# A change to a kernel

A Trainium2 kernel in Tile. Each change is traced through the code before it is run; then its result is given, and at the end why.

## The inputs

From the reference program:

~~~python
D_MODEL = 1024
BATCH = 1
SEQ = 256
DEPTH = 4
N_MIXERS = 3
N_A = (DEPTH + 2) // 3
N_B = (DEPTH + 1) // 3
N_C = DEPTH // 3
CONV_KERNEL = 31
DA_HEADS = 8
DA_HEAD_DIM = 64
Q_BLOCK = 128
GMLP_FFN = 6 * D_MODEL
GMLP_HALF = GMLP_FFN // 2
GMLP_GROUPS = 4
CHUNK = 128
FFN_DIM = ((8 * D_MODEL // 3 + 127) // 128) * 128
FFN_CONV = 3
ALPHA = (2 * DEPTH) ** 0.25
BETA = (8 * DEPTH) ** -0.25
LN_EPS = 1e-5
RMS_EPS = 1e-5
kernel_name = "hybrid_conv_diffattn_gmlp_deepnorm"
_first_inputs = setup_inputs
_narrow_inputs = setup_inputs
~~~

The reference program's inputs, by name, type and shape:

~~~text
x: float32 [1, 256, 1024]
a_w_in: float32 [2, 1024, 2048]
a_b_in: float32 [2, 2048]
a_w_dw: float32 [2, 31, 1024]
a_b_dw: float32 [2, 1024]
a_ln_g: float32 [2, 1024]
a_ln_b: float32 [2, 1024]
a_w_out: float32 [2, 1024, 1024]
a_b_out: float32 [2, 1024]
b_w_qkv: float32 [1, 1024, 3072]
b_lq1: float32 [1, 64]
b_lk1: float32 [1, 64]
b_lq2: float32 [1, 64]
b_lk2: float32 [1, 64]
b_subln_g: float32 [1, 128]
b_w_o: float32 [1, 1024, 1024]
c_w_in: float32 [1, 1024, 6144]
c_b_in: float32 [1, 6144]
c_ln_g: float32 [1, 3072]
c_ln_b: float32 [1, 3072]
c_w_s: float32 [1, 4, 128, 128]
c_b_s: float32 [1, 4, 128]
c_w_out: float32 [1, 3072, 1024]
c_b_out: float32 [1, 1024]
f_w_up: float32 [4, 1024, 5632]
f_b_up: float32 [4, 5632]
f_w_dw: float32 [4, 3, 5632]
f_b_dw: float32 [4, 5632]
f_w_down: float32 [4, 2816, 1024]
f_b_down: float32 [4, 1024]
ln_mix_g: float32 [4, 1024]
ln_mix_b: float32 [4, 1024]
ln_ffn_g: float32 [4, 1024]
ln_ffn_b: float32 [4, 1024]
~~~

## The kernel

This version passes the check below. Lines that stand in the diff are not repeated here, as marked.

~~~python
import math
from contextlib import ExitStack
import concourse.bass as bass
import concourse.tile as tile
from concourse import mybir
from concourse.masks import make_identity
from concourse._compat import with_exitstack
F32 = mybir.dt.float32
F32R = mybir.dt.float32r
BF16 = mybir.dt.bfloat16
AF = mybir.ActivationFunctionType
ALU = mybir.AluOpType
AX = mybir.AxisListType
P = 128
D = 1024
T = 256
KT = D // P
DEPTH = 4
F = 2816
NPAIR = F // 256
KW = 31
PAD = KW - 1
HEADS = 8
# ... lines 24 to 30 stand in the diff
    pe, dve, act, pool = nc.tensor, nc.vector, nc.scalar, nc.gpsimd
    const = ctx.enter_context(tc.tile_pool(name="const", bufs=1))
    wpool = ctx.enter_context(tc.tile_pool(name="wpool", bufs=4))
    vecs = ctx.enter_context(tc.tile_pool(name="vecs", bufs=1))
    small = ctx.enter_context(tc.tile_pool(name="small", bufs=8))
    accp = ctx.enter_context(tc.tile_pool(name="accp", bufs=1, space=bass.MemoryType.PSUM))
    mmp = ctx.enter_context(tc.tile_pool(name="mmp", bufs=4, space=bass.MemoryType.PSUM))
    ident = const.tile([P, P], F32, name="ident")
    make_identity(nc, ident)
    neghalf = const.tile([P, 1], F32, name="neghalf")
    pool.memset(neghalf, -0.5)
    def bank():
        return mmp.tile([P, 512], F32, name="mm", tag="mm")
    def acc_bank(t, h):
# ... lines 45 to 50 stand in the diff
        return raw
# ... lines 52 to 59 stand in the diff
    def unit_cols(w, c0, n=256, k0=0, kn=KT):
        return halves(load(cols(w, c0, n, k0, kn), kn, n), kn, n)
    def unit_rows(w, k0):
        return halves(load(w[k0 * P:(k0 + 2) * P, :].rearrange("(k p) n -> p k n", p=P), 2, D), 2, D)
    def split(dst_h, dst_l, raw):
        act.activation(out=dst_h, in_=raw, func=AF.Identity)
        dve.tensor_tensor(out=dst_l, in0=raw, in1=dst_h.bitcast(F32), op=ALU.subtract)
    def mm3(ps, lh, ll, rh, rl, start, stop):
        pe.matmul(out=ps, lhsT=lh, rhs=rh, start=start, stop=False)
        pe.matmul(out=ps, lhsT=lh, rhs=rl, start=False, stop=False)
        pe.matmul(out=ps, lhsT=ll, rhs=rh, start=False, stop=stop)
    def bcast(vec, n, name, pool_=None, bufs=None):
# ... lines 72 to 84 stand in the diff
    def rstd_of(var, eps, scale=1.0):
        ve = small.tile([P, 1], F32, name="ve")
        dve.tensor_scalar(out=ve, in0=var, scalar1=scale, scalar2=eps, op0=ALU.mult, op1=ALU.add)
        rs = small.tile([P, 1], F32, name="rs")
        pool.tensor_tensor(out=rs, in0=ve, in1=neghalf, op=ALU.pow)
        return rs
    def stats_of(chunks):
        st = small.tile([P, len(chunks), 6], F32, name="bnst", tag=f"bnst{len(chunks)}")
        for c, ap in enumerate(chunks):
            dve.bn_stats(out=st[:, c, :], in_=ap)
        mv = small.tile([P, 2], F32, name="mv")
        dve.bn_aggr(out=mv, in_=st)
        return mv, rstd_of(mv[:, 1:2], EPS)
    xa = [const.tile([P, D], F32, name=f"xa{t}") for t in range(2)]
# ... lines 99 to 127 stand in the diff
            s = slice(h * 512, (h + 1) * 512)
            dve.tensor_tensor(out=x[:, s], in0=acc[t][h], in1=x[:, s], op=ALU.add)
        mv, rs = stats_of([x[:, :512], x[:, 512:]])
# ... lines 131 to 149 stand in the diff
            for h in range(2):
# ... lines 151 to 169 stand in the diff
                hp = p.tile([P, T + 2], F32, name="hp", tag="hp", bufs=4)
                pool.memset(hp[:, 0:2], 0.0)
                act.activation(out=hp[:, 2:], in_=ps[:, :T], func=AF.Identity, bias=b_up[:, c:c + 1])
                act.activation(out=yy, in_=ps[:, :T].rearrange("p (t n) -> p t n", t=2), func=AF.Identity, scale=w2[:, c:c + 1], bias=cb[:, c:c + 1])
                for d, w_ in ((1, w1), (0, w0)):
                    dve.scalar_tensor_tensor(out=yy, in0=hp[:, d:d + T].rearrange("p (t n) -> p t n", t=2), scalar=w_[:, c:c + 1], in1=yy, op0=ALU.mult, op1=ALU.add)
            def up(pr):
                y = [p.tile([P, 2, 2, P], F32, name=f"y{s}", tag=f"y{s}") for s in range(2)]
                if pr == 0:
                    raws = [load(cols(wu, s * F), KT, 256) for s in range(2)]
                    bks = [[bank() for n in range(2)] for s in range(2)]
# ... lines 181 to 298 stand in the diff
                lk = bcast(ins["b_lk" + n][j], 64, "lk" + n, p, 1)
                dve.tensor_tensor(out=lq, in0=lq, in1=lk, op=ALU.mult)
                e = p.tile([P, 1], F32, name="le" + n, tag="le" + n, bufs=1)
                dve.reduce_sum(out=e, in_=lq, axis=AX.X)
                act.activation(out=e, in_=e, func=AF.Exp)
                es.append(e)
            nlam = p.tile([P, 1], F32, name="nlam", tag="nlam", bufs=1)
            dve.tensor_tensor(out=nlam, in0=es[0], in1=es[1], op=ALU.subtract)
            dve.tensor_scalar(out=nlam, in0=nlam, scalar1=lam_init, scalar2=-1.0, op0=ALU.add, op1=ALU.mult)
# ... lines 308 to 323 stand in the diff
            oh = p.tile([P, 2, HEADS, P], F32R, name="oh", tag="oh", bufs=1)
            ol = p.tile([P, 2, HEADS, P], F32R, name="ol", tag="ol", bufs=1)
            cnt = [0]
# ... lines 327 to 355 stand in the diff
                mx = small.tile([P, 2], F32, name="mx")
                dve.reduce_max(out=mx, in_=sv, axis=AX.X)
                dve.tensor_scalar(out=mx, in0=mx, scalar1=-0.125, scalar2=None, op0=ALU.mult)
                sm = small.tile([P, 2], F32, name="sm")
                for c in range(2):
                    act.activation(out=s[:, c, 0:nk], in_=s[:, c, 0:nk], func=AF.Exp, scale=0.125, bias=mx[:, c:c + 1], accum_out=sm[:, c:c + 1])
                rc = small.tile([P, 2], F32, name="rc")
                dve.reciprocal(out=rc, in_=sm)
                dve.tensor_tensor(out=rc[:, 1:2], in0=rc[:, 1:2], in1=nlam, op=ALU.mult)
# ... lines 365 to 377 stand in the diff
                sq = p.tile([P, P], F32, name="sq", tag="sq")
                ss = small.tile([P, 1], F32, name="ss")
# ... lines 380 to 441 stand in the diff
                for t in range(2):
                    mv, rs = mvs[t]
# ... lines 444 to 460 stand in the diff
                    for t in range(2):
                        pe.matmul(out=sv[:, (2 * t + n) * P:(2 * t + n + 1) * P], lhsT=v[t][:, c * P:(c + 1) * P], rhs=wsT[:, c // 6, :], start=True, stop=True)
                gi = pr // 3
                sb = p.tile([P, 4, P], F32, name="sb", tag="sb", bufs=1)
                dve.tensor_tensor(out=sb, in0=sv.rearrange("p (m t) -> p m t", t=P), in1=bs[:, gi:gi + 1, :].broadcast_to([P, 4, P]), op=ALU.add)
# ... lines 466 to 508 stand in the diff
        "f_w_up", "f_b_up", "f_w_dw", "f_b_dw", "f_w_down", "f_b_down",
        "ln_mix_g", "ln_mix_b", "ln_ffn_g", "ln_ffn_b"]
def kernel(**inputs):
    import numpy as _np
    import concourse.bacc as _bacc
    from concourse.bass_utils import run_bass_kernel_spmd as _run
    nc = _bacc.Bacc("TRN2", target_bir_lowering=False, num_devices=1)
    arrays, aps = {}, {}
    for name in _INS:
        a = _np.ascontiguousarray(inputs[name])
        arrays[f"in_{name}_dram"] = a
# ... lines 520 to 525 stand in the diff
~~~

## The check

Each version is built for the chip and then run in the instruction-level simulator with its race detector on. The run must end, and the outputs must be finite and agree with the reference within bounds. A version can fail by a data race, a semaphore race, a deadlock, NaN or inf, wrong values, a read of memory that it has not written, or a refusal by the build. The simulator fills memory that was never written with NaN and refuses most reads of bytes that still belong to an earlier tile. Tile gives a tile its slot at its first write; tiles of one tag take their slots in the order in which the code first writes them, while other ready work may be reordered; a deadlock over slots is found when the kernel is built. The race detector takes semaphore waits and drains, with what follows from them, as order. Queue order serves between TensorE's matmuls and transposes, except in the row-tile case below; on another engine it does not order a compute instruction's write after an earlier compute instruction's read, whatever the distance. It also counts as data races, when nothing orders them, two engines on one PSUM bank and 32-partition quadrant, reads included; two matmuls from different row tiles of one tiling mode into one bank and quadrant; and two Pool instructions in which different Q7 cores both read or both write the same 16 partitions, the cores being counted from each operand's start partition. A wait on an engine's compute instruction covers its earlier compute instructions. Most reads of SBUF or PSUM bytes last written under another tensor's name are refused, padding included.

## Change 1, to the kernel above

~~~diff
--- before.py
+++ after.py
@@ -24,7 +24,8 @@
 HALF = 3072
 ALPHA = (2 * DEPTH) ** 0.25
 EPS = 1e-5
-PE_TAPS = 8
+PE_TAPS = 10
+PE_TAPS_LAST = (10, 18)
 @with_exitstack
 def trunk(ctx: ExitStack, tc: tile.TileContext, ins, out):
     nc = tc.nc
@@ -45,6 +46,7 @@
         return accp.tile([P, 512], F32, name=f"acc{t}{h}", tag=f"acc{t}{h}")
     def accs():
         return [[acc_bank(t, h) for h in range(2)] for t in range(2)]
+    order = {}
     def load(src, a, b):
         raw = wpool.tile([P, a, b], F32, name="raw", tag="raw")
         nc.sync.dma_start(out=raw, in_=src)
@@ -52,8 +54,11 @@
     def halves(raw, a, b):
         hi = wpool.tile([P, a, b], F32R, name="whi", tag="whi")
         lo = wpool.tile([P, a, b], F32R, name="wlo", tag="wlo")
-        act.activation(out=hi, in_=raw, func=AF.Identity)
-        dve.tensor_tensor(out=lo, in0=raw, in1=hi.bitcast(F32), op=ALU.subtract)
+        with ExitStack() as st:
+            for ins_ in order.values():
+                st.enter_context(tc.issue_after(ins_))
+            act.activation(out=hi, in_=raw, func=AF.Identity)
+            dve.tensor_tensor(out=lo, in0=raw, in1=hi.bitcast(F32), op=ALU.subtract)
         return hi, lo
     def cols(w, c0, n=256, k0=0, kn=KT):
         return w[k0 * P:(k0 + kn) * P, c0:c0 + n].rearrange("(k p) n -> p k n", p=P)
@@ -72,13 +77,17 @@
         t = (pool_ or vecs).tile([P, n], F32, name=name, tag=name, bufs=bufs)
         nc.sync.dma_start(out=t, in_=vec.rearrange("(o n) -> o n", o=1).broadcast_to([P, n]))
         return t
-    def rows_to_cols(dst, srcs):
+    def load_rows(srcs):
+        tiles = []
+        for src in srcs:
+            t = vecs.tile([P, P], F32, name="prow", tag="prow", bufs=8)
+            nc.sync.dma_start(out=t[:src.shape[0], :], in_=src)
+            tiles.append((t, src.shape[0]))
+        return tiles
+    def to_cols(dst, tiles):
         n0 = 0
         ps = bank()
-        for src in srcs:
-            r = src.shape[0]
-            t = vecs.tile([P, P], F32, name="prow", tag="prow", bufs=2)
-            nc.sync.dma_start(out=t[:r, :], in_=src)
+        for t, r in tiles:
             pe.transpose(out=ps[:, n0:n0 + r], in_=t[:r, :], identity=ident[:r, :r])
             n0 += r
         dve.tensor_copy(dst[:, :n0], ps[:, :n0])
@@ -99,29 +108,25 @@
     xT = const.tile([P, 2, KT, P], F32, name="xT")
     xT_h = const.tile([P, 2, KT, P], F32R, name="xT_h")
     xT_l = const.tile([P, 2, KT, P], F32R, name="xT_l")
-    def to_channels(t, raw):
-        pss = []
+    def to_channels(t, lv):
         for q in range(2):
-            ps = bank()
+            ps = bank() if t == 0 else acc_bank(0, q)
             psv = ps.rearrange("p (k n) -> p k n", k=4)
             for k in range(4):
                 pe.transpose(out=psv[:, k, :], in_=xa[t][:, (4 * q + k) * P:(4 * q + k + 1) * P], identity=ident)
             sl = (slice(None), t, slice(4 * q, 4 * q + 4))
-            if raw:
-                if q:
-                    act.activation(out=xT[sl], in_=psv, func=AF.Identity)
-                else:
-                    dve.tensor_copy(xT[sl], psv)
-            pss.append((xT[sl] if raw else psv, xT_h[sl], xT_l[sl]))
-        return pss
-    def split_channels(pss):
-        for src, h, l in pss:
-            split(h, l, src)
-    def residual(t, nb):
-        if nb is None:
+            if q:
+                order["act"] = act.activation(out=xT[sl], in_=psv, func=AF.Identity).ins
+            else:
+                order["dve"] = dve.tensor_copy(xT[sl], psv).ins
+        if lv["halves"]:
+            for q in range(2):
+                sl = (slice(None), t, slice(4 * q, 4 * q + 4))
+                split(xT_h[sl], xT_l[sl], xT[sl])
+        if lv["nb"] is None:
             dve.tensor_scalar(out=xa[t], in0=xa[t], scalar1=ALPHA, scalar2=None, op0=ALU.mult)
         else:
-            dve.scalar_tensor_tensor(out=xa[t], in0=xa[t], scalar=ALPHA, in1=nb, op0=ALU.mult, op1=ALU.add)
+            dve.scalar_tensor_tensor(out=xa[t], in0=xa[t], scalar=ALPHA, in1=lv["nb"], op0=ALU.mult, op1=ALU.add)
     def layer_norm(t, acc, lv):
         x = xa[t]
         for h in range(2):
@@ -131,19 +136,38 @@
         for h in range(2):
             s = slice(h * 512, (h + 1) * 512)
             dve.scalar_tensor_tensor(out=x[:, s], in0=x[:, s], scalar=mv[:, 0:1], in1=lv["g"][:, s], op0=ALU.subtract, op1=ALU.mult)
-            dve.scalar_tensor_tensor(out=x[:, s], in0=x[:, s], scalar=rs, in1=lv["b"][:, s], op0=ALU.mult, op1=ALU.add)
+        for h in range(2):
+            s = slice(h * 512, (h + 1) * 512)
+            order["dve"] = dve.scalar_tensor_tensor(out=x[:, s], in0=x[:, s], scalar=rs, in1=lv["b"][:, s], op0=ALU.mult, op1=ALU.add).ins
             if lv["last"]:
                 nc.sync.dma_start(out=out[0, t * P:(t + 1) * P, s], in_=x[:, s])
-        if not lv["last"]:
-            pss = to_channels(t, lv["raw"])
-            split_channels(pss)
-            residual(t, lv["nb"])
-    def col_mm(ps, wt_, n, t, x, k, start, stop):
-        pe.matmul(out=ps[:, t * P:(t + 1) * P], lhsT=wt_[:, k, n * P:(n + 1) * P], rhs=x[:, t, k, :], start=start, stop=stop)
-    def proj_cols(ps, wh, wl, n):
+    def finish(acc, lv, steps):
+        for s in steps[0]:
+            s()
+        layer_norm(0, acc, lv)
+        for n, s in enumerate(steps[1]):
+            if n == 3 and not lv["last"]:
+                to_channels(0, lv)
+            s()
+        if len(steps[1]) < 4 and not lv["last"]:
+            to_channels(0, lv)
+        layer_norm(1, acc, lv)
+        return lambda: to_channels(1, lv)
+    def proj_cols(ps, ws, n):
+        wh, wl = ws
         for k in range(KT):
             mm3(ps[:, :T], wh[:, k, n * P:(n + 1) * P], wl[:, k, n * P:(n + 1) * P],
                 xT_h[:, :, k, :], xT_l[:, :, k, :], k == 0, k == KT - 1)
+    def proj_cols_f32(ps, w, n, t):
+        for k in range(KT):
+            pe.matmul(out=ps[:, t * P:(t + 1) * P], lhsT=w[:, k, n * P:(n + 1) * P], rhs=xT[:, t, k, :], start=k == 0, stop=k == KT - 1)
+    def proj_tokens(ps, ws, t):
+        for k in range(KT):
+            wh, wl = ws[k // 4]
+            mm3(ps, xT_h[:, t, k, :], xT_l[:, t, k, :], wh[:, k % 4, :], wl[:, k % 4, :], k == 0, k == KT - 1)
+    def proj_tokens_f32(ps, ws, t):
+        for k in range(KT):
+            pe.matmul(out=ps, lhsT=xT[:, t, k, :], rhs=ws[k // 4][:, k % 4, :], start=k == 0, stop=k == KT - 1)
     def proj_rows(acc, t, hh, hl, ws, kl, k0, nk):
         wh, wl = ws
         for k in range(2):
@@ -151,19 +175,21 @@
                 hs = slice(h * 512, (h + 1) * 512)
                 mm3(acc[t][h], hh[:, t, kl + k, :], hl[:, t, kl + k, :], wh[:, k, hs], wl[:, k, hs], k0 + k == 0, k0 + k == nk - 1)
     def ffn_params(i):
-        prm = vecs.tile([P, 264], F32, name="prm", tag="prm", bufs=2)
         bu = ins["f_b_up"][i].rearrange("(r c) -> r c", c=P)
         bd = ins["f_b_dw"][i].rearrange("(r c) -> r c", c=P)
         wd = ins["f_w_dw"][i].rearrange("k (r c) -> k r c", c=P)
-        rows_to_cols(prm, [bu, bd, wd[0], wd[1], wd[2]])
-        cb = prm[:, 220:264]
-        dve.tensor_tensor(out=cb, in0=prm[:, 176:220], in1=prm[:, 0:44], op=ALU.mult)
-        dve.tensor_tensor(out=cb, in0=cb, in1=prm[:, 44:88], op=ALU.add)
-        return [prm[:, 44 * k:44 * (k + 1)] for k in range(6)]
-    def ffn(i, prm, lv):
+        rows = load_rows([bu, bd, wd[0], wd[1], wd[2]])
+        def turned():
+            prm = vecs.tile([P, 264], F32, name="prm", tag="prm", bufs=2)
+            to_cols(prm, rows)
+            cb = prm[:, 220:264]
+            dve.tensor_tensor(out=cb, in0=prm[:, 176:220], in1=prm[:, 0:44], op=ALU.mult)
+            dve.tensor_tensor(out=cb, in0=cb, in1=prm[:, 44:88], op=ALU.add)
+            return [prm[:, 44 * k:44 * (k + 1)] for k in range(6)]
+        return turned
+    def ffn(i, prm, lv, turn, nxt):
         with tc.tile_pool(name=f"ffn{i}", bufs=2) as p:
             b_up, _, w0, w1, w2, cb = prm
-            acc = accs()
             wu, wdn = ins["f_w_up"][i], ins["f_w_down"][i]
             pend = []
             def taps(ps, c, yy):
@@ -181,118 +207,182 @@
                     for t in range(2):
                         for s in range(2):
                             for n in range(2):
-                                for k in range(KT):
-                                    col_mm(bks[s][n], raws[s], n, t, xT, k, k == 0, k == KT - 1)
+                                proj_cols_f32(bks[s][n], raws[s], n, t)
+                        if t == 0:
+                            turn()
                     for s in range(2):
                         for n in range(2):
                             taps(bks[s][n], s * 22 + n, y[s][:, :, n, :])
                 else:
                     for s in range(2):
-                        hi, lo = unit_cols(wu, s * F + pr * 256)
+                        ws = unit_cols(wu, s * F + pr * 256)
                         for n in range(2):
                             ps = bank()
-                            proj_cols(ps, hi, lo, n)
+                            proj_cols(ps, ws, n)
                             taps(ps, s * 22 + pr * 2 + n, y[s][:, :, n, :])
                 act.activation(out=y[0], in_=y[0], func=AF.Silu)
                 dve.tensor_tensor(out=y[0], in0=y[0], in1=y[1], op=ALU.mult)
-                hh = p.tile([P, 2, 2, P], F32R, name="hh", tag="hh", bufs=4)
-                hl = p.tile([P, 2, 2, P], F32R, name="hl", tag="hl", bufs=4)
+                hh = p.tile([P, 2, 2, P], F32R, name="hh", tag="hh", bufs=5)
+                hl = p.tile([P, 2, 2, P], F32R, name="hl", tag="hl", bufs=5)
                 split(hh, hl, y[0])
                 pend.append((pr, hh, hl))
-            def down(items):
-                ws = [unit_rows(wdn, 2 * pr) for pr, _, _ in items]
-                for t in range(2):
-                    for (pr, hh, hl), w in zip(items, ws):
-                        proj_rows(acc, t, hh, hl, w, 0, 2 * pr, 22)
-                    if items[-1][0] == NPAIR - 1:
-                        layer_norm(t, acc, lv)
+            def down(pr, hh, hl, w, t):
+                proj_rows(acc, t, hh, hl, w, 0, 2 * pr, 22)
             for pr in range(NPAIR):
                 up(pr)
-                if pr >= 2 and pr < NPAIR - 1:
-                    down([pend.pop(0)])
-            down(pend)
-    def proj_out(hh, hl, w, lv):
-        acc = accs()
-        ws = [unit_rows(w, 2 * q) for q in range(4)]
-        for t in range(2):
-            for q in range(4):
-                proj_rows(acc, t, hh, hl, ws[q], 2 * q, 2 * q, KT)
-            layer_norm(t, acc, lv)
+                if pr == 0:
+                    acc = accs()
+                if pr == 3 and nxt:
+                    nxt = nxt()
+                if pr == 6 and nxt:
+                    nxt = nxt()
+                if pr >= 3 and pr < NPAIR - 1:
+                    it = pend.pop(0)
+                    w = unit_rows(wdn, 2 * it[0])
+                    for t in range(2):
+                        down(*it, w, t)
+            its = [(*it, unit_rows(wdn, 2 * it[0])) for it in pend]
+            return finish(acc, lv, [[lambda it=it, t=t: down(*it, t) for it in its] for t in range(2)]), nxt
     def conv_params(j):
-        prm = vecs.tile([P, 40 + KW * 8], F32, name="cprm", tag="cprm", bufs=1)
         rws = [ins["a_b_in"][j].rearrange("(r c) -> r c", c=P)] + \
               [ins[n][j].rearrange("(r c) -> r c", c=P) for n in ("a_b_dw", "a_ln_g", "a_ln_b")]
         wrow = ins["a_w_dw"][j].rearrange("k (r c) -> (k r) c", c=P)
-        rows_to_cols(prm, rws + [wrow[0:124], wrow[124:248]])
-        return prm
-    def conv(j, prm, lv):
+        rows = load_rows(rws + [wrow[0:124], wrow[124:248]])
+        def turned():
+            prm = vecs.tile([P, 40 + KW * 8], F32, name="cprm", tag="cprm")
+            to_cols(prm, rows)
+            return prm
+        return turned
+    def conv_weights(j, pr):
+        return [load(cols(ins["a_w_in"][j], s * D + pr * 256), KT, 256) for s in (1, 0)]
+    def conv(j, prm, lv, turn, nxt, w_first):
         with tc.tile_pool(name=f"conv{j}", bufs=2) as p:
-            b_in, b_dw, lg, lb, wt = prm[:, 0:16], prm[:, 16:24], prm[:, 24:32], prm[:, 32:40], prm[:, 40:]
             hp = p.tile([P, KT, PAD + T], F32, name="chp", tag="chp", bufs=1)
             pool.memset(hp[:, :, 0:PAD], 0.0)
             cv = p.tile([P, KT, T], F32, name="cv", tag="cv", bufs=1)
-            win = ins["a_w_in"][j]
-            def tap(c, k):
-                return hp[:, c, k:k + T], wt[:, k * 8 + c:k * 8 + c + 1]
-            for pr in range(4):
-                wa, wg = load(cols(win, pr * 256), KT, 256), load(cols(win, D + pr * 256), KT, 256)
-                bks = [[bank() for s in range(2)] for n in range(2)]
+            wout = ins["a_w_out"][j]
+            def project(pr, ws=None):
+                ws = ws or conv_weights(j, pr)
+                bks = [[acc_bank(n, s) if pr == 1 else bank() for s in range(2)] for n in range(2)]
                 for t in range(2):
-                    for n in range(2):
-                        for s, w_ in ((1, wg), (0, wa)):
-                            for k in range(KT):
-                                col_mm(bks[n][s], w_, n, t, xT, k, k == 0, k == KT - 1)
+                    for n, s in ((0, 0), (1, 0), (0, 1), (1, 1)) if pr == 0 and t == 0 else ((0, 0), (0, 1), (1, 0), (1, 1)):
+                        proj_cols_f32(bks[n][s], ws[s], n, t)
+                    if pr == 0 and t == 0:
+                        turn()
+                return bks
+            b0 = project(0, w_first)
+            if callable(prm):
+                prm = prm()
+            b_in, b_dw, lg, lb, wt = prm[:, 0:16], prm[:, 16:24], prm[:, 24:32], prm[:, 32:40], prm[:, 40:]
+            def glu(pr, bks):
                 for n in range(2):
                     c = 2 * pr + n
                     sg = p.tile([P, T], F32, name="sg", tag="sg")
-                    act.activation(out=sg, in_=bks[n][1][:, :T], func=AF.Sigmoid, bias=b_in[:, 8 + c:9 + c])
-                    dve.scalar_tensor_tensor(out=hp[:, c, PAD:], in0=bks[n][0][:, :T], scalar=b_in[:, c:c + 1], in1=sg, op0=ALU.add, op1=ALU.mult)
-                for k in range(PE_TAPS, KW):
+                    act.activation(out=sg, in_=bks[n][0][:, :T], func=AF.Sigmoid, bias=b_in[:, 8 + c:9 + c])
+                    dve.scalar_tensor_tensor(out=hp[:, c, PAD:], in0=bks[n][1][:, :T], scalar=b_in[:, c:c + 1], in1=sg, op0=ALU.add, op1=ALU.mult)
+            def w_tap(c, k):
+                return wt[:, k * 8 + c:k * 8 + c + 1]
+            def dve_taps(pr, k0, k1, t0=0, t1=T, first=PE_TAPS):
+                for k in range(k0, k1):
                     for c in (2 * pr, 2 * pr + 1):
-                        y = cv[:, c, :]
-                        x_, w_ = tap(c, k)
-                        if k == PE_TAPS:
-                            dve.tensor_scalar(out=y, in0=x_, scalar1=w_, scalar2=b_dw[:, c:c + 1], op0=ALU.mult, op1=ALU.add)
+                        y, x_ = cv[:, c, t0:t1], hp[:, c, k + t0:k + t1]
+                        if k == first:
+                            dve.tensor_scalar(out=y, in0=x_, scalar1=w_tap(c, k), scalar2=b_dw[:, c:c + 1], op0=ALU.mult, op1=ALU.add)
                         else:
-                            dve.scalar_tensor_tensor(out=y, in0=x_, scalar=w_, in1=y, op0=ALU.mult, op1=ALU.add)
-            tm = [[acc_bank(t, h) for h in range(2)] for t in range(2)]
+                            dve.scalar_tensor_tensor(out=y, in0=x_, scalar=w_tap(c, k), in1=y, op0=ALU.mult, op1=ALU.add)
             def region(c, t):
                 return tm[t][c // 4][:, (c % 4) * P:(c % 4 + 1) * P]
-            for c in range(KT):
-                for k in range(PE_TAPS):
-                    dg = p.tile([P, P], F32, name="dg", tag="dg", bufs=16)
-                    act.activation(out=dg, in_=ident, func=AF.Identity, scale=wt[:, k * 8 + c:k * 8 + c + 1])
-                    for t in range(2):
-                        pe.matmul(out=region(c, t), lhsT=hp[:, c, k + t * P:k + (t + 1) * P], rhs=dg, start=c % 4 == 0 and k == 0, stop=False)
-            for c in range(KT):
+            def pe_taps(pr, k0, k1, ts=(0, 1)):
+                for k in range(k0, k1):
+                    for c in (2 * pr, 2 * pr + 1):
+                        dg = p.tile([P, P], F32, name="dg", tag="dg", bufs=12)
+                        act.activation(out=dg, in_=ident, func=AF.Identity, scale=w_tap(c, k))
+                        for t in ts:
+                            pe.matmul(out=region(c, t), lhsT=hp[:, c, k + t * P:k + (t + 1) * P], rhs=dg, start=c % 4 == 0 and k == 0, stop=False)
+            def add_rest(pr, t):
+                for c in (2 * pr, 2 * pr + 1):
+                    pe.matmul(out=region(c, t), lhsT=cv[:, c, t * P:(t + 1) * P], rhs=ident, start=False, stop=c % 4 == 3)
+            n0, n1 = PE_TAPS_LAST
+            KM = (PE_TAPS + KW) // 2
+            glu(0, b0)
+            dve_taps(0, PE_TAPS, KM)
+            b1 = project(1)
+            glu(1, b1)
+            dve_taps(0, KM, KW)
+            tm = accs()
+            dve_taps(1, PE_TAPS, KM)
+            b2 = project(2)
+            nxt = nxt()
+            glu(2, b2)
+            dve_taps(1, KM, KW)
+            pe_taps(0, 0, PE_TAPS)
+            pe_taps(1, 0, PE_TAPS)
+            b3 = project(3)
+            dve_taps(2, PE_TAPS, KM)
+            glu(3, b3)
+            nxt = nxt()
+            ws = [unit_rows(wout, 0)]
+            dve_taps(2, KM, KW)
+            pe_taps(2, 0, PE_TAPS)
+            pe_taps(3, 0, n0)
+            ws.append(unit_rows(wout, 2))
+            for pr in range(3):
                 for t in range(2):
-                    pe.matmul(out=region(c, t), lhsT=cv[:, c, t * P:(t + 1) * P], rhs=ident, start=False, stop=c % 4 == 3)
+                    add_rest(pr, t)
+            dve_taps(3, n0, KW, 0, P, n0)
+            add_rest(3, 0)
             z = [p.tile([P, D], F32, name=f"z{t}", tag=f"z{t}", bufs=1) for t in range(2)]
-            sw = p.tile([P, 2, KT, P], F32, name="sw", tag="sw", bufs=1)
             hh = p.tile([P, 2, KT, P], F32R, name="chh", tag="chh", bufs=1)
             hl = p.tile([P, 2, KT, P], F32R, name="chl", tag="chl", bufs=1)
             def normalise(t):
                 mv, rs = stats_of([tm[t][0], tm[t][1]])
                 for h in range(2):
-                    dve.tensor_scalar(out=z[t][:, h * 512:(h + 1) * 512], in0=tm[t][h], scalar1=mv[:, 0:1], scalar2=rs, op0=ALU.subtract, op1=ALU.mult)
+                    order["dve"] = dve.tensor_scalar(out=z[t][:, h * 512:(h + 1) * 512], in0=tm[t][h], scalar1=mv[:, 0:1], scalar2=rs, op0=ALU.subtract, op1=ALU.mult).ins
+            def activate(t):
                 for q in range(2):
                     ps = bank()
                     for n in range(4):
                         pe.transpose(out=ps[:, n * P:(n + 1) * P], in_=z[t][:, (4 * q + n) * P:(4 * q + n + 1) * P], identity=ident)
+                    sw = p.tile([P, 4, P], F32, name="sw", tag="sw")
                     for n in range(4):
                         c = 4 * q + n
-                        act.activation(out=sw[:, t, c, :], in_=ps[:, n * P:(n + 1) * P], func=AF.Silu, scale=lg[:, c:c + 1], bias=lb[:, c:c + 1])
+                        act.activation(out=sw[:, n, :], in_=ps[:, n * P:(n + 1) * P], func=AF.Silu, scale=lg[:, c:c + 1], bias=lb[:, c:c + 1])
                     sl = (slice(None), t, slice(4 * q, 4 * q + 4))
-                    split(hh[sl], hl[sl], sw[sl])
-            for t in range(2):
-                normalise(t)
-            proj_out(hh, hl, ins["a_w_out"][j], lv)
-    def attention(li, j, lv):
+                    split(hh[sl], hl[sl], sw)
+            normalise(0)
+            pe_taps(3, n0, n1, (1,))
+            dve_taps(3, n1, KW, P, T, n1)
+            activate(0)
+            add_rest(3, 1)
+            normalise(1)
+            ws += [unit_rows(wout, 4), unit_rows(wout, 6)]
+            acc = accs()
+            def step(t, q):
+                proj_rows(acc, t, hh, hl, ws[q], 2 * q, 2 * q, KT)
+                if t == 0 and q == 1:
+                    activate(1)
+            return finish(acc, lv, [[lambda t=t, q=q: step(t, q) for q in range(4)] for t in range(2)]), nxt
+    def attention_params(li, j):
+        rows = load_rows([ins["b_subln_g"][j:j + 1, :]])
+        lam_init = 0.8 - 0.6 * math.exp(-0.3 * li)
+        def turned():
+            sub = vecs.tile([P, 8], F32, name="sub")
+            to_cols(sub, rows)
+            dve.tensor_scalar(out=sub[:, 1:2], in0=sub[:, 0:1], scalar1=1.0 - lam_init, scalar2=None, op0=ALU.mult)
+            return sub
+        return turned
+    def attention(li, j, sub, lv, turn, nxt):
         lam_init = 0.8 - 0.6 * math.exp(-0.3 * li)
         with tc.tile_pool(name=f"attn{j}", bufs=2) as p:
-            sub = p.tile([P, 8], F32, name="sub", tag="sub", bufs=1)
-            rows_to_cols(sub, [ins["b_subln_g"][j:j + 1, :]])
-            dve.tensor_scalar(out=sub[:, 1:2], in0=sub[:, 0:1], scalar1=1.0 - lam_init, scalar2=None, op0=ALU.mult)
+            w = ins["b_w_qkv"][j]
+            v = p.tile([P, 2, D], F32, name="v", tag="v", bufs=1)
+            raws = [load(cols(w, 2 * D, 512, 4 * kk, 4), 4, 512) for kk in range(2)]
+            for t in range(2):
+                ps = bank()
+                proj_tokens_f32(ps, raws, t)
+                if t == 0:
+                    turn()
+                act.activation(out=v[:, t, 0:512], in_=ps, func=AF.Identity)
             es = []
             for n in ("1", "2"):
                 lq = bcast(ins["b_lq" + n][j], 64, "lq" + n, p, 1)
@@ -308,16 +398,11 @@
             mask = p.tile([P, 2 * P], F32, name="mask", tag="mask", bufs=1)
             pool.memset(mask, 0.0)
             pool.affine_select(out=mask[:, P:], in_=mask[:, P:], pattern=[[-1, P]], compare_op=ALU.is_ge, fill=-1e30, base=0, channel_multiplier=1)
-            w = ins["b_w_qkv"][j]
-            v = p.tile([P, 2, D], F32, name="v", tag="v", bufs=1)
-            ws = [[unit_cols(w, 2 * D + c * 512, 512, 4 * kk, 4) for kk in range(2)] for c in range(2)]
+            ws = [unit_cols(w, 2 * D + 512, 512, 4 * kk, 4) for kk in range(2)]
             for t in range(2):
-                for c in range(2):
-                    vp = bank()
-                    for kt in range(KT):
-                        wh, wl = ws[c][kt // 4]
-                        mm3(vp, xT_h[:, t, kt, :], xT_l[:, t, kt, :], wh[:, kt % 4, :], wl[:, kt % 4, :], kt == 0, kt == KT - 1)
-                    act.activation(out=v[:, t, c * 512:(c + 1) * 512], in_=vp, func=AF.Identity)
+                ps = bank()
+                proj_tokens(ps, ws, t)
+                act.activation(out=v[:, t, 512:], in_=ps, func=AF.Identity)
             qz = [p.tile([P, 2, T], F32, name=f"qz{n}", tag=f"qz{n}", bufs=1) for n in range(4)]
             for q in qz:
                 pool.memset(q, 0.0)
@@ -327,29 +412,29 @@
             def abank():
                 cnt[0] += 1
                 return acc_bank(cnt[0] % 4 // 2, cnt[0] % 2)
-            def project(hp_):
+            def projections(hp_):
                 wq = unit_cols(w, hp_ * 256)
                 wk = unit_cols(w, D + hp_ * 256)
-                res = []
-                for n in range(2):
+                res = [[None, None], [None, None]]
+                def q_step(n):
                     ps = bank()
-                    proj_cols(ps, *wq, n)
-                    q_ = qz[(2 * hp_ + n) % 4]
+                    proj_cols(ps, wq, n)
+                    q_ = res[n][0] = qz[(2 * hp_ + n) % 4]
                     for c in range(2):
                         act.activation(out=q_[c * 64:(c + 1) * 64, c, :], in_=ps[c * 64:(c + 1) * 64, :T], func=AF.Identity)
+                def k_step(n):
                     ps = bank()
-                    proj_cols(ps, *wk, n)
-                    k_ = p.tile([P, T], F32, name="kT", tag="kT", bufs=4)
+                    proj_cols(ps, wk, n)
+                    k_ = res[n][1] = p.tile([P, T], F32, name="kT", tag="kT", bufs=4)
                     act.activation(out=k_, in_=ps[:, :T], func=AF.Identity)
-                    res.append((q_, k_))
-                return res
+                return res, [lambda: q_step(0), lambda: k_step(0), lambda: q_step(1), lambda: k_step(1)]
             def weights(qT, kT, t):
                 nk = (t + 1) * P
                 ps = abank()
                 psv = ps.rearrange("p (c n) -> p c n", c=2)[:, :, 0:nk]
                 for c in range(2):
                     pe.matmul(out=psv[:, c, :], lhsT=qT[:, c, t * P:(t + 1) * P], rhs=kT[:, 0:nk], start=True, stop=True)
-                s = p.tile([P, 2, T], F32, name="s", tag="s", bufs=3)
+                s = p.tile([P, 2, T], F32, name="s", tag="s", bufs=4)
                 sv = s[:, :, 0:nk]
                 mk = mask[:, 2 * P - nk:].unsqueeze(1).broadcast_to([P, 2, nk])
                 dve.tensor_tensor(out=sv, in0=psv, in1=mk, op=ALU.add)
@@ -365,13 +450,15 @@
                 dve.tensor_scalar(out=s[:, 0, 0:nk], in0=s[:, 0, 0:nk], scalar1=rc[:, 0:1], scalar2=None, op0=ALU.mult)
                 dve.scalar_tensor_tensor(out=s[:, 0, 0:nk], in0=s[:, 1, 0:nk], scalar=rc[:, 1:2], in1=s[:, 0, 0:nk], op0=ALU.mult, op1=ALU.add)
                 return s
-            def values(h, s, t, on):
+            def turn_weights(s, t):
                 nk = (t + 1) * P
                 pa = abank()
                 for kb in range(t + 1):
                     pe.transpose(out=pa[:, kb * P:(kb + 1) * P], in_=s[:, 0, kb * P:(kb + 1) * P], identity=ident)
-                aT = p.tile([P, T], F32, name="aT", tag="aT")
+                aT = p.tile([P, T], F32, name="aT", tag="aT", bufs=4)
                 dve.tensor_copy(aT[:, 0:nk], pa[:, 0:nk])
+                return aT
+            def values(h, aT, t, on):
                 po = abank()
                 for kb in range(t + 1):
                     pe.matmul(out=po[:, 0:P], lhsT=aT[:, kb * P:(kb + 1) * P], rhs=v[:, kb, h * P:(h + 1) * P], start=kb == 0, stop=kb == t)
@@ -380,62 +467,103 @@
                 act.activation(out=sq, in_=po[:, 0:P], func=AF.Square, accum_out=ss)
                 rs = rstd_of(ss, EPS, 1.0 / P)
                 act.activation(out=on[:, t, :], in_=po[:, 0:P], func=AF.Identity, scale=rs)
-            def heads(hp_, qk):
+            def turn_head(h, on):
+                ps = abank()
+                for t in range(2):
+                    pe.transpose(out=ps[:, t * P:(t + 1) * P], in_=on[:, t, :], identity=ident)
+                pst = ps[:, :T].rearrange("p (t n) -> p t n", t=2)
+                act.activation(out=oh[:, :, h, :], in_=pst, func=AF.Identity, scale=sub[:, 1:2])
+                dve.scalar_tensor_tensor(out=ol[:, :, h, :], in0=pst, scalar=sub[:, 1:2], in1=oh[:, :, h, :].bitcast(F32), op0=ALU.mult, op1=ALU.subtract)
+            def run(pair, pieces, before):
+                hp_, qk = pair
                 sw = [[weights(qk[n][0], qk[n][1], t) for t in range(2)] for n in range(2)]
+                pieces[0]()
+                before()
+                pieces[1]()
+                aT = [[turn_weights(sw[n][t], t) for t in range(2)] for n in range(2)]
+                pieces[2]()
+                on = [p.tile([P, 2, P], F32, name="on", tag="on", bufs=4) for n in range(2)]
                 for n in range(2):
-                    h = 2 * hp_ + n
-                    on = p.tile([P, 2, P], F32, name="on", tag="on")
                     for t in range(2):
-                        values(h, sw[n][t], t, on)
-                    ps = abank()
-                    for t in range(2):
-                        pe.transpose(out=ps[:, t * P:(t + 1) * P], in_=on[:, t, :], identity=ident)
-                    pst = ps[:, :T].rearrange("p (t n) -> p t n", t=2)
-                    act.activation(out=oh[:, :, h, :], in_=pst, func=AF.Identity, scale=sub[:, 1:2])
-                    dve.scalar_tensor_tensor(out=ol[:, :, h, :], in0=pst, scalar=sub[:, 1:2], in1=oh[:, :, h, :].bitcast(F32), op0=ALU.mult, op1=ALU.subtract)
-            qk = project(0)
-            for hp_ in range(4):
-                nxt = project(hp_ + 1) if hp_ < 3 else None
-                heads(hp_, qk)
-                qk = nxt
-            proj_out(oh, ol, ins["b_w_o"][j], lv)
-    def gmlp(j, lv):
-        with tc.tile_pool(name=f"gmlp{j}", bufs=2) as p:
-            bu = p.tile([P, 24], F32, name="gbu", tag="gbu", bufs=1)
-            rows_to_cols(bu, [ins["c_b_in"][j][0:HALF].rearrange("(r c) -> r c", c=P)])
-            wsT = p.tile([P, 4, P], F32, name="wsT", tag="wsT", bufs=1)
-            rows_to_cols(wsT.rearrange("p g t -> p (g t)"), [ins["c_w_s"][j, gi] for gi in range(4)])
+                        values(2 * hp_ + n, aT[n][t], t, on[n])
+                pieces[3]()
+                def end():
+                    for n in range(2):
+                        turn_head(2 * hp_ + n, on[n])
+                return end
+            qk, st = projections(0)
+            for s in st:
+                s()
+            prm = nxt()
+            end = lambda: None
+            for hp_ in range(3):
+                nqk, st = projections(hp_ + 1)
+                end = run((hp_, qk), st, end)
+                qk = nqk
+            prm = prm()
+            wo = [unit_rows(ins["b_w_o"][j], 2 * q) for q in range(4)]
+            abank = bank
+            acc = accs()
+            def step(t, q):
+                proj_rows(acc, t, oh, ol, wo[q], 2 * q, 2 * q, KT)
+            end = run((3, qk), [lambda: step(0, 0), lambda: step(0, 1), lambda: step(0, 2), lambda: None], end)
+            return finish(acc, lv, [[lambda: step(1, 0), end, lambda: step(0, 3)], [lambda q=q: step(1, q) for q in (1, 2, 3)]]), prm
+    def gmlp_params(j):
+        rows_b = load_rows([ins["c_b_in"][j][0:HALF].rearrange("(r c) -> r c", c=P)])
+        rows_w = load_rows([ins["c_w_s"][j, gi] for gi in range(4)])
+        bs = vecs.tile([P, 4, P], F32, name="bs")
+        nc.sync.dma_start(out=bs, in_=ins["c_b_s"][j].rearrange("(o g) t -> o g t", o=1).broadcast_to([P, 4, P]))
+        def turned():
+            bu = vecs.tile([P, 24], F32, name="gbu")
+            to_cols(bu, rows_b)
+            wsT = vecs.tile([P, 4, P], F32, name="wsT")
+            to_cols(wsT.rearrange("p g t -> p (g t)"), rows_w)
             for gi in range(4):
                 pool.affine_select(out=wsT[:, gi, :], in_=wsT[:, gi, :], pattern=[[1, P]], compare_op=ALU.is_ge, fill=0.0, base=0, channel_multiplier=-1)
-            bs = p.tile([P, 4, P], F32, name="bs", tag="bs", bufs=1)
-            nc.sync.dma_start(out=bs, in_=ins["c_b_s"][j].rearrange("(o g) t -> o g t", o=1).broadcast_to([P, 4, P]))
+            return bu, wsT, bs
+        return turned
+    def gmlp(j, prm, lv, turn, nxt):
+        bu, wsT, bs = prm
+        with tc.tile_pool(name=f"gmlp{j}", bufs=2) as p:
             w = ins["c_w_in"][j]
             v = [p.tile([P, HALF], F32, name=f"gv{t}", tag=f"gv{t}", bufs=1) for t in range(2)]
             st = [p.tile([P, 6, 6], F32, name=f"gst{t}", tag=f"gst{t}", bufs=1) for t in range(2)]
-            def v_chunks(cl):
-                ws, bv = {}, {}
-                for c in cl:
-                    bv[c] = bcast(ins["c_b_in"][j][HALF + c * 512:HALF + (c + 1) * 512], 512, "gbv", p, 2)
-                    ws[c] = [unit_cols(w, HALF + c * 512, 512, 4 * kk, 4) for kk in range(2)]
+            def v_chunk(c):
+                cs = slice(c * 512, (c + 1) * 512)
+                src = [cols(w, HALF + c * 512, 512, 4 * kk, 4) for kk in range(2)]
+                ws = [load(s, 4, 512) if c == 0 else halves(load(s, 4, 512), 4, 512) for s in src]
+                bv = bcast(ins["c_b_in"][j][HALF + c * 512:HALF + (c + 1) * 512], 512, "gbv", p, 2)
                 for t in range(2):
-                    for c in cl:
-                        cs = slice(c * 512, (c + 1) * 512)
-                        vp = bank()
-                        for kt in range(KT):
-                            wh, wl = ws[c][kt // 4]
-                            mm3(vp, xT_h[:, t, kt, :], xT_l[:, t, kt, :], wh[:, kt % 4, :], wl[:, kt % 4, :], kt == 0, kt == KT - 1)
-                        dve.tensor_tensor(out=v[t][:, cs], in0=vp, in1=bv[c], op=ALU.add)
-                        act.activation(out=v[t][:, cs], in_=v[t][:, cs], func=AF.Gelu)
-                        dve.bn_stats(out=st[t][:, c, :], in_=v[t][:, cs])
-            v_chunks([0, 1])
-            for c in range(2, 6):
-                v_chunks([c])
+                    vp = bank()
+                    if c == 0:
+                        proj_tokens_f32(vp, ws, t)
+                        if t == 0:
+                            turn()
+                    else:
+                        proj_tokens(vp, ws, t)
+                    dve.tensor_tensor(out=v[t][:, cs], in0=vp, in1=bv, op=ALU.add)
+                    act.activation(out=v[t][:, cs], in_=v[t][:, cs], func=AF.Gelu)
+                    dve.bn_stats(out=st[t][:, c, :], in_=v[t][:, cs])
+            v_chunk(0)
+            for c in range(1, 6):
+                v_chunk(c)
+            pend = []
+            us = {}
+            def project(pr):
+                ws = unit_cols(w, pr * 256)
+                u = us[pr] = p.tile([P, 2, 2, P], F32, name="u", tag="u", bufs=3)
+                for n in range(2):
+                    c = 2 * pr + n
+                    ps = bank()
+                    proj_cols(ps, ws, n)
+                    act.activation(out=u[:, :, n, :], in_=ps[:, :T].rearrange("p (t n) -> p t n", t=2), func=AF.Gelu, bias=bu[:, c:c + 1])
+            project(0)
             mvs = []
             for t in range(2):
                 mv = small.tile([P, 2], F32, name="mv")
                 dve.bn_aggr(out=mv, in_=st[t])
                 mvs.append((mv, rstd_of(mv[:, 1:2], EPS)))
-            for c in range(6):
+            def normalise(c):
                 cs = slice(c * 512, (c + 1) * 512)
                 gv = bcast(ins["c_ln_g"][j][cs], 512, "glg", p, 1)
                 bv = bcast(ins["c_ln_b"][j][cs], 512, "glb", p, 1)
@@ -444,17 +572,10 @@
                     dve.scalar_tensor_tensor(out=v[t][:, cs], in0=v[t][:, cs], scalar=mv[:, 0:1], in1=gv, op0=ALU.subtract, op1=ALU.mult)
                     dve.scalar_tensor_tensor(out=v[t][:, cs], in0=v[t][:, cs], scalar=rs, in1=bv, op0=ALU.mult, op1=ALU.add)
             acc = accs()
-            pend = []
             def gate(pr):
-                hi, lo = unit_cols(w, pr * 256)
-                u = p.tile([P, 2, 2, P], F32, name="u", tag="u", bufs=3)
+                u = us.pop(pr)
                 hh = p.tile([P, 2, 2, P], F32R, name="ghh", tag="ghh", bufs=4)
                 hl = p.tile([P, 2, 2, P], F32R, name="ghl", tag="ghl", bufs=4)
-                for n in range(2):
-                    c = 2 * pr + n
-                    ps = bank()
-                    proj_cols(ps, hi, lo, n)
-                    act.activation(out=u[:, :, n, :], in_=ps[:, :T].rearrange("p (t n) -> p t n", t=2), func=AF.Gelu, bias=bu[:, c:c + 1])
                 sv = bank()
                 for n in range(2):
                     c = 2 * pr + n
@@ -466,43 +587,52 @@
                 dve.tensor_tensor(out=u, in0=sb.rearrange("p (t n) q -> p t n q", t=2), in1=u, op=ALU.mult)
                 split(hh, hl, u)
                 pend.append((pr, hh, hl))
-            def down(items):
-                ws = [unit_rows(ins["c_w_out"][j], 2 * pr) for pr, _, _ in items]
-                for t in range(2):
-                    for (pr, hh, hl), w_ in zip(items, ws):
-                        proj_rows(acc, t, hh, hl, w_, 0, 2 * pr, 24)
-                    if items[-1][0] == 11:
-                        layer_norm(t, acc, lv)
+            def down(pr, hh, hl, w_, t):
+                proj_rows(acc, t, hh, hl, w_, 0, 2 * pr, 24)
+            normalise(0)
             for pr in range(12):
+                if pr in (4, 8):
+                    nxt = nxt()
+                if pr < 11:
+                    project(pr + 1)
+                if pr % 2 == 0 and pr < 10:
+                    normalise(pr // 2 + 1)
                 gate(pr)
                 if pr >= 2 and pr < 11:
-                    down([pend.pop(0)])
-            down(pend)
+                    it = pend.pop(0)
+                    w_ = unit_rows(ins["c_w_out"][j], 2 * it[0])
+                    for t in range(2):
+                        down(*it, w_, t)
+            its = [(*it, unit_rows(ins["c_w_out"][j], 2 * it[0])) for it in pend]
+            return finish(acc, lv, [[lambda it=it, t=t: down(*it, t) for it in its] for t in range(2)]), nxt
     mix_bias = [ins["a_b_out"][0], None, ins["c_b_out"][0], ins["a_b_out"][1]]
-    def ln_vectors(kind, i, nbias, raw, last=False):
+    def ln_vectors(kind, i, nbias, halves_, last=False):
         return {"g": bcast(ins[f"ln_{kind}_g"][i], D, "lng"), "b": bcast(ins[f"ln_{kind}_b"][i], D, "lnb"),
-                "nb": None if nbias is None else bcast(nbias, D, "nb"), "raw": raw, "last": last}
-    for t in range(2):
+                "nb": None if nbias is None else bcast(nbias, D, "nb"), "halves": halves_, "last": last}
+    def load_x(t):
         nc.sync.dma_start(out=xa[t], in_=ins["x"][0, t * P:(t + 1) * P, :])
-    nb = bcast(mix_bias[0], D, "nb")
-    for t in range(2):
-        to_channels(t, True)
-        residual(t, nb)
-    cprm = conv_params(0)
+    load_x(0)
+    first = {"halves": False}
+    w_first = conv_weights(0, 0)
+    load_x(1)
+    prm = conv_params(0)
+    first["nb"] = bcast(mix_bias[0], D, "nb")
+    to_channels(0, first)
+    def turn():
+        to_channels(1, first)
     for i in range(DEPTH):
         lv = ln_vectors("mix", i, ins["f_b_down"][i], True)
-        prm = ffn_params(i)
+        nxt = lambda i=i: ffn_params(i)
         if i % 3 == 0:
-            conv(i // 3, cprm, lv)
+            turn, prm = conv(i // 3, prm, lv, turn, nxt, w_first if i == 0 else None)
         elif i % 3 == 1:
-            attention(i, i // 3, lv)
+            turn, prm = attention(i, i // 3, prm, lv, turn, nxt)
         else:
-            gmlp(i // 3, lv)
+            turn, prm = gmlp(i // 3, prm, lv, turn, nxt)
         last = i == DEPTH - 1
-        lv = ln_vectors("ffn", i, None if last else mix_bias[i + 1], (i + 1) % 3 == 0, last)
-        if (i + 1) % 3 == 0 and not last:
-            cprm = conv_params((i + 1) // 3)
-        ffn(i, prm, lv)
+        lv = ln_vectors("ffn", i, None if last else mix_bias[i + 1], (i + 1) % 3 != 0, last)
+        nxt = [lambda: conv_params((i + 1) // 3), lambda: attention_params(i + 1, (i + 1) // 3), lambda: gmlp_params((i + 1) // 3)][(i + 1) % 3]
+        turn, prm = ffn(i, prm, lv, turn, None if last else nxt)
 _INS = ["x", "a_w_in", "a_b_in", "a_w_dw", "a_b_dw", "a_ln_g", "a_ln_b", "a_w_out", "a_b_out",
         "b_w_qkv", "b_lq1", "b_lk1", "b_lq2", "b_lk2", "b_subln_g", "b_w_o",
         "c_w_in", "c_b_in", "c_ln_g", "c_ln_b", "c_w_s", "c_b_s", "c_w_out", "c_b_out",
@@ -520,6 +650,7 @@
         aps[name] = nc.dram_tensor(f"in_{name}_dram", a.shape, mybir.dt.from_np(a.dtype), kind="ExternalInput").ap()
     out = nc.dram_tensor("out_0_dram", (1, T, D), F32, kind="ExternalOutput").ap()
     with tile.TileContext(nc) as tc:
-        trunk(tc, aps, out)
+        with tc.manual_schedule(engines={mybir.EngineType.PE}):
+            trunk(tc, aps, out)
     r = _run(nc, [arrays], core_ids=[0])
     return r.results[0]["out_0_dram"]
~~~

### Trace

**Step 1. The diff in order.**
- Constants: `PE_TAPS` goes from 8 to 10; `PE_TAPS_LAST = (10, 18)` is new.
- `order` and `halves`: NoSync edges behind the last recorded ACT or DVE instruction, on tags `raw`, `whi`, `wlo`.
- `rows_to_cols` becomes `load_rows` (`prow`, now 8 buffers) and `to_cols` (one `mm` bank, transposes, one copy).
- `to_channels(t, lv)`: t=0 uses `bank()`, t=1 uses `acc_bank(0, q)`. The split and the residual are folded in.
- `layer_norm`, `finish`: the turn of token half 1 is handed to the next block as `turn`.
- `proj_*` helpers; `ffn_params` in two stages; `ffn` with `hh`/`hl` at 5 buffers.
- `conv_params` in two stages; conv reordered, `dg` at 12, `sw` cut to a quarter and double-buffered, projection 1 in the acc banks.
- attention: `s`, `aT`, `on` at 4 buffers; `sub` in `vecs`.
- gmlp: `bs`, `gbu`, `wsT` in `vecs`; `project` runs one pair ahead of `gate`.
- Driver: params and turns are passed along. The PE engine goes under `manual_schedule`.

**Step 2. Start of the driver.** The order is `load_x(0)`, `conv_weights(0, 0)` (two `raw` tiles of 4), `load_x(1)`, then `prm = conv_params(0)`. That call issues six `prow` loads: 4 vectors and 2 blocks of 124 rows, in 8 slots. The rows are 16+8+8+8+124+124 = 288, which equals 40 + 31*8, and 288 fp32 columns are 1152 bytes, inside one bank. `to_channels(0, first)` takes two `mm` banks. Each is evacuated to `xT` by `tensor_copy` or `activation`, so both come free. `ident` is written before any of this.

**Step 3. What is `prm` on entry to conv 0?** `conv_params` ends with `return turned`, so `prm` is a function and no row has been transposed yet. The driver passes it straight to `conv(i // 3, prm, lv, turn, nxt, ...)`. Inside, `if callable(prm): prm = prm()` is true for i=0.

**Step 4. Banks in `project(0, w_first)`.** With pr=0, `acc_bank(n, s) if pr == 1 else bank()` takes `bank()` four times. `mmp` has `bufs=4` and one tag, `mm`. The first writes in PE order at t=0 are b0[0][0], b0[1][0], b0[0][1], b0[1][1]. The first two may take the slots the step 2 turns left; after the fourth, all four slots hold b0. The call `turn()` runs `to_channels(1, first)` in `acc_bank(0, 0)` and `acc_bank(0, 1)`, so it needs no `mm` slot. The t=1 products then write the other 128 columns of the same four b0 tiles. That part can run.

**Step 5. Who frees a b0 tile?** The only readers are in `glu(0, b0)`: `act.activation(out=sg, in_=bks[n][0][:, :T], ..., bias=b_in[:, 8 + c:9 + c])` and `dve.scalar_tensor_tensor(... in0=bks[n][1][:, :T], scalar=b_in[:, c:c + 1], in1=sg ...)`. Both read `b_in = prm[:, 0:16]`.

**Step 6. Who writes `b_in`?** `turned` calls `to_cols(prm, rows)`, which does `ps = bank()`, six `pe.transpose` into `ps`, then `dve.tensor_copy(dst[:, :n0], ps[:, :n0])`. This `ps` is the fifth `mm` tile while four are live. Its first transpose needs a slot from one of the four b0 tiles. A b0 tile is released only after `glu(0)` reads it. `glu(0)` needs `prm`, `prm` needs the copy, and the copy needs that transpose. The circle is closed.

Could reordering open it? The transposes depend only on `prow` and `ident`, but tiles of one tag are first written in code order, so `ps` cannot go ahead of b0, and PE is held in program order too. Could the acc banks help? They are other tags, and PSUM is full at 4 + 4 banks. Nothing opens the circle, and a slot deadlock is found at build.

**Step 7. The same place elsewhere.** For conv 1 (i=3), the preceding ffn runs `nxt = nxt()` at pr=3 (loads) and at pr=6 (`turned`), both after that pair's banks have their `taps` readers. The `prm` handed over is a tile, so `callable` is false. In attention and gmlp the params also arrive turned. For ffn 0, conv calls `nxt()` after `project(2)` (loads only) and again after `glu(3, b3)`, where `to_cols` wants a bank whose readers are all already in the code. Only conv 0 meets the circle.

**Step 8. Space, in bytes per partition, at 32-byte padding.** `wpool` 98304; const 33312. `vecs` is 12288 + 4096 (`prow`) + 2112 + 1152 + 32 + 2048 + 96 + 2048 = 23872. `small` is 2304. The base is 157792. Conv adds 9152 + 8192 + 2048 + 6144 + 8192 + 16384 + 4096 = 54208, giving 212000 against about 212,800. Attention adds lq/lk 1024, le and nlam 96, mask 1024, v, qz, oh, ol, s 40960, kT, aT, on 12288, sq 1024, which is 56416 and gives 214208.

That is over by about 1,400 if every small buffer is padded by itself. If padding is per tag or absent, about 1.6 KB comes off and attention fits at about 212600. How the padding is counted per buffer is not printed, and the Trainium skill's SBUF page gives only about 208 KiB usable. A refusal for space is therefore possible and not certain.

**Step 9. Other places, briefly.** In ffn up(0), four `mm` banks are held while `turn()` uses acc banks. `acc = accs()` comes after it, and the old acc[0] banks were read by `layer_norm(0)`. The conv accumulations of `pe_taps` start each bank once, with `start=c % 4 == 0 and k == 0`. The group for c=4 opens bank h=1 before c=5 to 7 write there, as the `has_written` rule in the Trainium skill's PSUM page asks. For pair 3 at t=0, PE does taps 0 to 9 and DVE 10 to 30; at t=1, PE does 0 to 17 and DVE 18 to 30, so all 31 are covered. In attention, `abank = bank` takes effect before the acc tiles are claimed. Nothing there comes ahead of step 6.

**Step 10. Weighing.** The circle at `prm = prm()` in the first conv is certain on every schedule: four `mm` slots held by b0, a fifth wanted by the transposes that produce b0's bias. The space total is the only rival that could be met sooner, and it turns on unprinted padding detail. The forecast is a deadlock over slots found while the kernel is built.

Verdict before the run: it deadlocks (chance of passing: 4 in 100).

### Result

The version was refused by the build.

~~~text
ValueError: Not enough space for pool "attn0" with 55.09375 kb per partition, max_allocated=0 in MemoryType.SB. There was 53.75 kb per partition left
  Pool allocated at kernel.py:376
  line 654, in kernel: trunk(tc, aps, out)
~~~

## Trying a fix

Step 8 reached attention's 56416 bytes, the message's 55.09375 kb, but left the refusal open. The message leaves 53.75 kb, 55040 bytes: 1376 short. The diff's 8 `prow` buffers, `bs`, `gbu` and `wsT` in `vecs` set it off. Gmlp, uncounted there, is worse: `gv` 24576, `gst` 320, `gbv` 4096, `glg` and `glb` 4096, `u` 6144, `ghh` and `ghl` 16384, `sb` 2048 make 57664, short by 2624. Both pools need room. At most six rows wait at once, so `prow` can be 6 (1024); `prm` sets never overlap (1056); `cprm` and `wsT` never live together and can share a slot (1152). That frees 3232 without cutting a working buffer. Step 6's circle stands behind this refusal, so `prm()` moves ahead of `project(0, w_first)`.

~~~diff
--- before.py
+++ after.py
@@ -81,5 +81,5 @@
         tiles = []
         for src in srcs:
-            t = vecs.tile([P, P], F32, name="prow", tag="prow", bufs=8)
+            t = vecs.tile([P, P], F32, name="prow", tag="prow", bufs=6)
             nc.sync.dma_start(out=t[:src.shape[0], :], in_=src)
             tiles.append((t, src.shape[0]))
@@ -181,5 +181,5 @@
         rows = load_rows([bu, bd, wd[0], wd[1], wd[2]])
         def turned():
-            prm = vecs.tile([P, 264], F32, name="prm", tag="prm", bufs=2)
+            prm = vecs.tile([P, 264], F32, name="prm", tag="prm", bufs=1)
             to_cols(prm, rows)
             cb = prm[:, 220:264]
@@ -250,5 +250,5 @@
         rows = load_rows(rws + [wrow[0:124], wrow[124:248]])
         def turned():
-            prm = vecs.tile([P, 40 + KW * 8], F32, name="cprm", tag="cprm")
+            prm = vecs.tile([P, 40 + KW * 8], F32, name="cprm", tag="mixprm")
             to_cols(prm, rows)
             return prm
@@ -271,7 +271,7 @@
                         turn()
                 return bks
-            b0 = project(0, w_first)
             if callable(prm):
                 prm = prm()
+            b0 = project(0, w_first)
             b_in, b_dw, lg, lb, wt = prm[:, 0:16], prm[:, 16:24], prm[:, 24:32], prm[:, 32:40], prm[:, 40:]
             def glu(pr, bks):
@@ -517,5 +517,5 @@
             bu = vecs.tile([P, 24], F32, name="gbu")
             to_cols(bu, rows_b)
-            wsT = vecs.tile([P, 4, P], F32, name="wsT")
+            wsT = vecs.tile([P, 4, P], F32, name="wsT", tag="mixprm")
             to_cols(wsT.rearrange("p g t -> p (g t)"), rows_w)
             for gi in range(4):
~~~

The room grows to 58272 bytes: attention's 56416 and gmlp's 57664 fit, the latter with 608 to spare. Each shared slot's last reader stands before its next writer in the code. The first conv's parameter bank is copied out before b0 takes four banks. The main risk is a hidden fault elsewhere, such as `nb`, whose old tile is read by the deferred `turn` after the new tile's load in code; the load must be able to wait while weight loads pass it. Chance of passing: 70 in 100.

The patched version passed the check.

The run confirms that the patched version builds and passes; it was not run on a chip. The patch cures the fault. The cause lists `prow`, `bs`, `gbu` and `wsT` as what "set it off", which is incomplete: without the growth inside `attn0`, attention would have fitted. Moving `prm()` adds order: the first projection now queues behind the parameter loads, an overlap given up. No run tested that hunk or the gmlp hunks alone.

## Why change 1 failed

The change grew both sides, and `attn0` needed both to overflow. Inside the pool, `s` went from 3 to 4 buffers (+2048), `aT` from 2 to 4 (+2048) and `on` from 2 to 4 (+2048). Outside it, `vecs` took `prow` at 8 buffers instead of 2 (+3072), and `bs`, `wsT`, `gbu` and `sub` moved in (4224). The deciding rule is that the open pools must fit one partition together. It comes from the message.

Before the change the room beside `attn0` was larger by 7296 bytes, and its own need was smaller by 6112, with `sub` then inside it.

For gmlp the three tiles that moved out of its pool cancel against `vecs`; its shortage, by count and not by a run, comes from `prow` and the 32 bytes of `sub`.

The refusal is raised inside `trunk(tc, aps, out)`, while Tile schedules only on leaving the TileContext. It therefore precedes any slot deadlock.

On a chip. The build refuses this version, so no program exists and nothing reaches a chip.

The trace in hindsight. Step 8 had the total and step 10 ranked it second. Its base of 157792 is 160 bytes below the 157952 that the message implies if the limit is 212992; no printed line settles that gap. Even so, it already found 214208 against about 212,800. It then assumed that padding might be "per tag or absent", although its own count applied 32-byte padding throughout.

Step 8 also never added up the `gmlp` pool. With the trace's own base that pool is about 2,600 over, more than the roughly 1.6 KB that the padding doubt could remove.

Step 10 set a fault found by scheduling ahead of one met while the code is traced. No run reached the circle of step 6 in the failing version, so it was neither confirmed nor refuted. The patched version does not have it, because `prm = prm()` now comes before the four b0 banks are written.

To carry over. When a change raises `bufs` or moves tiles into a pool that stays open, add up every block's pool with padded buffers, not only the first suspect. Rank a space refusal raised while the kernel is traced ahead of a slot deadlock found by scheduling.
